# Semaphores around the spill of the convolved x rows to DRAM and their reload in the hybrid SSD/gMLP step

A Trainium2 kernel in raw Bass, reviewed for correctness before it was run.

## The reference

~~~python
import jax, jax.numpy as jnp
from jax import lax
import numpy as np
D_MODEL = 1024
BATCH = 1
SEQ = 128
DEPTH = 2
DEC_BATCH = 1
DEC_SEQ = 512
PAST_LEN = 128
GRID_W = 64
D_SSM = 1024
HEAD_DIM_SSM = 64
N_HEADS_SSM = D_SSM // HEAD_DIM_SSM
N_GROUPS_SSM = 4
D_STATE = 128
D_CONV = 5
SSD_CHUNK = 128
CONV_DIM = D_SSM + 2 * N_GROUPS_SSM * D_STATE
D_GMLP = 1024
N_GROUPS_GMLP = 8
GMLP_GROUP_DIM = D_GMLP // N_GROUPS_GMLP
GMLP_CHUNK = 128
IN_SIZES = (CONV_DIM, D_SSM, 2 * N_HEADS_SSM, D_GMLP, D_GMLP, D_GMLP, D_MODEL, D_MODEL)
D_IN = CONV_DIM + D_SSM + 2 * N_HEADS_SSM + 3 * D_GMLP + 2 * D_MODEL
EPS = 1e-6
kernel_name = 'hybrid_ssd_gmlp_diffusion_step'
def _split_points(sizes):
    pts, acc = [], 0
    for s in sizes[:-1]:
        acc += s
        pts.append(acc)
    return pts
def rms_norm(x, w):
    xf = x.astype(jnp.float32)
    y = xf * lax.rsqrt(jnp.mean(xf * xf, axis=-1, keepdims=True) + EPS)
    return (y * w.astype(jnp.float32)).astype(x.dtype)
def layer_norm(x, w, b):
    xf = x.astype(jnp.float32)
    mu = jnp.mean(xf, axis=-1, keepdims=True)
    xc = xf - mu
    y = xc * lax.rsqrt(jnp.mean(xc * xc, axis=-1, keepdims=True) + EPS)
    return (y * w.astype(jnp.float32) + b.astype(jnp.float32)).astype(x.dtype)
def _dwconv(x, w, b):
    y = lax.conv_general_dilated(x, w[:, None, :], window_strides=(1,), padding='SAME',
                                 dimension_numbers=('NWC', 'WIO', 'NWC'),
                                 feature_group_count=x.shape[-1])
    return y + b
def _grid_to_col_major(t, rows):
    b, l = t.shape[:2]
    rest = t.shape[2:]
    return t.reshape((b, rows, GRID_W) + rest).swapaxes(1, 2).reshape((b, l) + rest)
def _col_major_to_grid(t, rows):
    b, l = t.shape[:2]
    rest = t.shape[2:]
    return t.reshape((b, GRID_W, rows) + rest).swapaxes(1, 2).reshape((b, l) + rest)
def _segsum(a):
    cs = jnp.cumsum(a, axis=-1)
    diff = cs[..., :, None] - cs[..., None, :]
    t = a.shape[-1]
    mask = jnp.tril(jnp.ones((t, t), dtype=bool))
    return jnp.where(mask, diff, -jnp.inf)
def _ssd_scan(x, dt, a, b_mat, c_mat, h0):
    bsz, l, h, p = x.shape
    n = b_mat.shape[-1]
    rep = h // b_mat.shape[2]
    nc = l // SSD_CHUNK
    bh = jnp.repeat(b_mat, rep, axis=2).reshape(bsz, nc, SSD_CHUNK, h, n)
    chh = jnp.repeat(c_mat, rep, axis=2).reshape(bsz, nc, SSD_CHUNK, h, n)
    xc = (x * dt[..., None]).reshape(bsz, nc, SSD_CHUNK, h, p)
    a_dt = (dt * a).reshape(bsz, nc, SSD_CHUNK, h).transpose(0, 3, 1, 2)
    a_cum = jnp.cumsum(a_dt, axis=-1)
    lmat = jnp.exp(_segsum(a_dt))
    y_diag = jnp.einsum('bclhn,bcshn,bhcls,bcshp->bclhp', chh, bh, lmat, xc)
    decay_states = jnp.exp(a_cum[..., -1:] - a_cum)
    states = jnp.einsum('bcshn,bhcs,bcshp->bchpn', bh, decay_states, xc)
    states = jnp.concatenate([h0[:, None], states], axis=1)
    chunk_decay = jnp.exp(_segsum(jnp.pad(a_cum[..., -1], ((0, 0), (0, 0), (1, 0)))))
    new_states = jnp.einsum('bhzc,bchpn->bzhpn', chunk_decay, states)
    states_in, final = new_states[:, :-1], new_states[:, -1]
    y_off = jnp.einsum('bclhn,bchpn,bhcl->bclhp', chh, states_in, jnp.exp(a_cum))
    return (y_diag + y_off).reshape(bsz, l, h, p), final
def _ssd_branch(xbc_raw, dt_raw, z, h0, conv_w, conv_b, dt_bias, a_log, d_skip, ssm_norm_w, rows):
    col_major = rows is not None
    if col_major:
        xbc_raw = _grid_to_col_major(xbc_raw, rows)
        dt_raw = _grid_to_col_major(dt_raw, rows)
    xbc = jax.nn.silu(_dwconv(xbc_raw, conv_w, conv_b))
    bsz, l, _ = xbc.shape
    xs, bm, cm = jnp.split(xbc, [D_SSM, D_SSM + N_GROUPS_SSM * D_STATE], axis=-1)
    f32 = jnp.float32
    xs = xs.reshape(bsz, l, N_HEADS_SSM, HEAD_DIM_SSM).astype(f32)
    bm = bm.reshape(bsz, l, N_GROUPS_SSM, D_STATE).astype(f32)
    cm = cm.reshape(bsz, l, N_GROUPS_SSM, D_STATE).astype(f32)
    dt = jax.nn.softplus(dt_raw.astype(f32).reshape(bsz, l, 2, N_HEADS_SSM) + dt_bias.astype(f32))
    a = -jnp.exp(a_log.astype(f32))
    h0 = h0.astype(f32)
    y_f, h_f = _ssd_scan(xs, dt[:, :, 0], a[0], bm, cm, h0[:, 0])
    y_b, h_b = _ssd_scan(jnp.flip(xs, 1), jnp.flip(dt[:, :, 1], 1), a[1],
                         jnp.flip(bm, 1), jnp.flip(cm, 1), h0[:, 1])
    y = y_f + jnp.flip(y_b, 1) + d_skip.astype(f32)[:, None] * xs
    y = y.reshape(bsz, l, D_SSM).astype(z.dtype)
    if col_major:
        y = _col_major_to_grid(y, rows)
    y = rms_norm(y * jax.nn.silu(z), ssm_norm_w)
    return y, jnp.stack([h_f, h_b], axis=1)
def _gmlp_branch(u_raw, v_raw, z, ln_w, ln_b, w_sp, b_sp):
    u = jax.nn.gelu(u_raw)
    v = layer_norm(jax.nn.gelu(v_raw), ln_w, ln_b)
    bsz, l, _ = v.shape
    vg = v.reshape(bsz, l // GMLP_CHUNK, GMLP_CHUNK, N_GROUPS_GMLP, GMLP_GROUP_DIM)
    s = jnp.einsum('gts,bnsgc->bntgc', w_sp, vg) + b_sp.T[None, None, :, :, None]
    return u * s.reshape(bsz, l, D_GMLP) * jax.nn.silu(z)
def _layer(x, mod, h0, lw, rows):
    (w_in, norm_w, conv_w, conv_b, dt_bias, a_log, d_skip, ssm_norm_w, w_out_m,
     sgu_ln_w, sgu_ln_b, w_sp, b_sp, w_out_g, w_out) = lw
    shift, scale, gate = jnp.split(mod, 3, axis=-1)
    h = rms_norm(x, norm_w) * (1 + scale[:, None]) + shift[:, None]
    proj = h @ w_in
    xbc_raw, z_m, dt_raw, u_raw, v_raw, z_g, gl_m, gl_g = jnp.split(
        proj, _split_points(IN_SIZES), axis=-1)
    y_m, h_fin = _ssd_branch(xbc_raw, dt_raw, z_m, h0, conv_w, conv_b, dt_bias, a_log,
                             d_skip, ssm_norm_w, rows)
    y_g = _gmlp_branch(u_raw, v_raw, z_g, sgu_ln_w, sgu_ln_b, w_sp, b_sp)
    merged = jax.nn.sigmoid(gl_m) * (y_m @ w_out_m) + jax.nn.sigmoid(gl_g) * (y_g @ w_out_g)
    return x + gate[:, None] * (merged @ w_out), h_fin
def setup_inputs(seed: int = 0) -> dict:
    key = jax.random.key(seed)
    ks = jax.random.split(key, 24)
    nrm = jax.random.normal
    f32 = jnp.float32
    dt_lo = CONV_DIM + D_SSM
    dt_hi = dt_lo + 2 * N_HEADS_SSM
    w_in = nrm(ks[5], (DEPTH, D_MODEL, D_IN), f32) * D_MODEL ** -0.5
    w_in = w_in.at[:, :, dt_lo:dt_hi].multiply(0.1)
    dt_init = jnp.exp(jax.random.uniform(ks[8], (DEPTH, 2, N_HEADS_SSM), f32,
                                         np.log(1e-3), np.log(1e-1)))
    dt_bias = dt_init + jnp.log(-jnp.expm1(-dt_init))
    return {
        'x_prompt': nrm(ks[0], (BATCH, SEQ, D_MODEL), f32),
        'x_sample': nrm(ks[1], (DEC_BATCH, DEC_SEQ, D_MODEL), f32),
        'state_ssm': 0.5 * nrm(ks[2], (DEC_BATCH, DEPTH, 2, N_HEADS_SSM, HEAD_DIM_SSM, D_STATE), f32),
        'c': nrm(ks[3], (DEC_BATCH, D_MODEL), f32),
        'c_ctx': nrm(ks[4], (D_MODEL,), f32),
        'w_ada': nrm(ks[6], (DEPTH, D_MODEL, 3 * D_MODEL), f32) * 0.5 * D_MODEL ** -0.5,
        'b_ada': 0.01 * nrm(ks[7], (DEPTH, 3 * D_MODEL), f32),
        'norm_w': 1.0 + 0.1 * nrm(ks[9], (DEPTH, D_MODEL), f32),
        'w_in': w_in,
        'conv_w': nrm(ks[10], (DEPTH, D_CONV, CONV_DIM), f32) * D_CONV ** -0.5,
        'conv_b': 0.01 * nrm(ks[11], (DEPTH, CONV_DIM), f32),
        'dt_bias': dt_bias,
        'a_log': jnp.log(jax.random.uniform(ks[12], (DEPTH, 2, N_HEADS_SSM), f32, 1.0, 16.0)),
        'd_skip': 1.0 + 0.1 * nrm(ks[13], (DEPTH, N_HEADS_SSM), f32),
        'ssm_norm_w': 1.0 + 0.1 * nrm(ks[14], (DEPTH, D_SSM), f32),
        'w_out_m': nrm(ks[15], (DEPTH, D_SSM, D_MODEL), f32) * D_SSM ** -0.5,
        'sgu_ln_w': 1.0 + 0.1 * nrm(ks[16], (DEPTH, D_GMLP), f32),
        'sgu_ln_b': 0.1 * nrm(ks[17], (DEPTH, D_GMLP), f32),
        'w_sp': nrm(ks[18], (DEPTH, N_GROUPS_GMLP, GMLP_CHUNK, GMLP_CHUNK), f32) * GMLP_CHUNK ** -0.5,
        'b_sp': 1.0 + 0.1 * nrm(ks[19], (DEPTH, N_GROUPS_GMLP, GMLP_CHUNK), f32),
        'w_out_g': nrm(ks[20], (DEPTH, D_GMLP, D_MODEL), f32) * D_GMLP ** -0.5,
        'w_out': nrm(ks[21], (DEPTH, D_MODEL, D_MODEL), f32) * D_MODEL ** -0.5,
        'final_norm_w': 1.0 + 0.1 * nrm(ks[22], (D_MODEL,), f32),
    }
def reference(x_prompt, x_sample, state_ssm, c, c_ctx, w_ada, b_ada, norm_w, w_in, conv_w,
              conv_b, dt_bias, a_log, d_skip, ssm_norm_w, w_out_m, sgu_ln_w, sgu_ln_b,
              w_sp, b_sp, w_out_g, w_out, final_norm_w):
    rows = x_sample.shape[1] // GRID_W
    h_ctx = x_prompt
    h_lat = x_sample
    h0_ctx = jnp.zeros((x_prompt.shape[0], 2, N_HEADS_SSM, HEAD_DIM_SSM, D_STATE), jnp.float32)
    silu_c = jax.nn.silu(c)
    silu_cctx = jax.nn.silu(c_ctx)[None, :]
    ctx_states = []
    for i in range(DEPTH):
        lw = (w_in[i], norm_w[i], conv_w[i], conv_b[i], dt_bias[i], a_log[i], d_skip[i],
              ssm_norm_w[i], w_out_m[i], sgu_ln_w[i], sgu_ln_b[i], w_sp[i], b_sp[i],
              w_out_g[i], w_out[i])
        mod_ctx = silu_cctx @ w_ada[i] + b_ada[i]
        mod_lat = silu_c @ w_ada[i] + b_ada[i]
        h_ctx, st = _layer(h_ctx, mod_ctx, h0_ctx, lw, None)
        ctx_states.append(st.astype(x_prompt.dtype))
        h_lat, _ = _layer(h_lat, mod_lat, state_ssm[:, i], lw, rows if i % 2 == 1 else None)
    new_state_ssm = jnp.stack(ctx_states, axis=1)
    y_prompt = rms_norm(h_ctx, final_norm_w)
    y_sample = rms_norm(h_lat, final_norm_w)
    return (y_prompt, y_sample, new_state_ssm)
_drawn_inputs = setup_inputs
def setup_inputs(seed=0):
    import zlib
    import numpy as np
    out = dict(_drawn_inputs(seed))
    spreads = {}
    factors = {'conv_b': 2.886,
     'd_skip': 12.576,
     'sgu_ln_w': 5.518,
     'sgu_ln_b': 4.897,
     'b_sp': 5.325,
     'ssm_norm_w': 2.768}
    for name, (base, spread) in spreads.items():
        noise = np.random.default_rng([zlib.crc32(name.encode()), seed]).standard_normal(out[name].shape)
        drawn = base * np.exp(spread * noise) if base else spread * noise
        out[name] = __import__('jax').numpy.asarray(drawn.astype(out[name].dtype))
    for name, factor in factors.items():
        out[name] = (out[name] * factor).astype(out[name].dtype)
    return out
~~~

## The kernel before

This version failed with a semaphore race:

~~~text
SemaphoreRace: DVE (I-13995) waits for semaphore $220 xf_stored >= 32, which can be met by Activation (I-11771) (incremented it to 16), Activation (I-11772) (incremented it to 32) and also by Activation (I-11792) (incremented it to 48), Activation (I-11793) (incremented it to 64): on hardware the wait may pass after either.
~~~

Parts that the change does not touch are left out, as marked.

~~~python
from contextlib import ExitStack
import concourse.bass as bass
from concourse import mybir
P = 128
DEPTH, DM = 2, 1024
KC = DM // P
CTX, LAT = 128, 512
TOK = CTX + LAT
HALF = TOK // 2
GW, GH = 64, LAT // 64
NCH = TOK // P
NH, HD, NG = 16, 64, 4
HPG = NH // NG
GC = HPG * HD
TAPS = 5
PAD = TAPS // 2
CW = CTX + PAD + LAT
LAT0 = CTX + PAD
RAW = CW + 2 * PAD
PITCH = (RAW + 7) // 8 * 8
NCONV = 16
EPS = 1e-6
N_TILES = 1 + NCONV + 8 + 16 + 8 + 32 + 8
DT_AT = 1
LAST = ((0, 2), (2, 5))
V_AT = (2, 5, 8, 11, 14, 17, 20, 24)
CONV_AT = tuple(p for p in range(25) if p != DT_AT and p not in V_AT)
T_UZ, T_G, T_ZM, T_M, T_OUT = 25, 41, 57, 65, 81
RAWT, NRAW = 4, 2
DTG = 4
WQ = 4
# ... lines 32 to 47 left out
ALU = mybir.AluOpType
ACT = mybir.ActivationFunctionType
AXX = mybir.AxisListType.X
A_UNITS = [(c, g) for g in range(NG) for c in range(NCH)]
B_UNITS = [(c, g) for c in range(NCH) for g in range(NG)]
NU = len(A_UNITS)
A_AT = [(19 + a, 2) for a in range(7)] + [(26 + a // 3, 2 + 3 * (a % 3)) for a in range(14)]
X_AT = [(p + 2, 8 if p + 1 in V_AT else 5) for p in CONV_AT[8:]]
VT_AT = [(p + 1, 6 if p < RAWT else 3) for p in V_AT]
PBB_AT = (27, 8)
SP_AT = [(30, 4), (31, 4), (32, 4), (34, 4), (36, 4), (38, 4), (39, 6), (40, 6)]
B_AT = [divmod(8 * T_G + 6 * b, 8) for b in range(NU + 2)]
B_AT = [(T_G - 2, 4), (T_G - 1, 8)] + [(p, k + 1) for p, k in B_AT[2:]]
STANDS = sorted([(at, "a", n) for n, at in enumerate(A_AT)] + [(at, "x", n) for n, at in enumerate(X_AT)]
                + [(at, "v", n) for n, at in enumerate(VT_AT)] + [(PBB_AT, "pbb", 0)]
                + [(at, "sp", n) for n, at in enumerate(SP_AT)] + [(at, "b", n) for n, at in enumerate(B_AT)])
TPS = [(what, n) for at, what, n in STANDS if what in ("x", "v")]
def stands(p):
# ... lines 66 to 68 left out
JOBS_FIRST = [(0, q, h) for h in (0, 1) for q in (1, 0)]
NF = len(JOBS_FIRST)
JOBS_LATER = [(0, 2, 0), (0, 2, 1)] + [(1, q, h) for q in (1, 0, 2) for h in (0, 1)]
ADA_AT = [[T_ZM + n + 4 for n in range(5)] + [T_M + n + 1 for n in range(15)] + [T_OUT + n + 1 for n in range(4)],
          [T_M + n + 1 for n in range(8)]]
ADA_BASE = (0, 24)
JOB_AT = [{T_M: 1, T_M + 4: 2, T_M + 8: 3, T_M + 12: 4, T_OUT + 1: 5, T_OUT + 5: 6}, {T_M + 6: 7, T_M + 10: 8}]
# ... lines 76 to 82 left out
def order_dve():
# ... lines 84 to 89 left out
    for j, (p, k) in enumerate(SP_AT):
        out += [(8 * p + k + 4, "sp", j), (8 * p + k + 7, "yglo", j)]
    out += [(8 * p + k, "b", n) for n, (p, k) in enumerate(B_AT)]
    return [(what, n) for at, what, n in sorted(out)]
# ... lines 94 to 105 left out
def build(nc, xT, wts, wada, cT, bada, normw, finalw, ssmw, convw, dtb, alog, dskip, lnw, lnb,
          wsp, bsp, h0, yT, st_out, x_mid, cum_dram):
    ctx = ExitStack()
    mga_dram = nc.dram_tensor("mga_dram", (P, KC, TOK), F32, kind="Internal").ap()
    xf_dram = nc.dram_tensor("xf_dram", (P, KC, TOK), F32, kind="Internal").ap()
    ex_dram = nc.dram_tensor("ex_dram", (DEPTH, NG, 2, HPG, TOK), F32, kind="Internal").ap()
# ... lines 112 to 124 left out
    ACTB = KC * TOK * 4
# ... lines 126 to 156 left out
    cvt = place("cvt", [P, PITCH], r_t + 16 * PITCH)
    xo = place("xo", [P, 2, PITCH], r_t + 20 * PITCH)
    scp = place("scp", [P, KC, 32], r_t + 20 * PITCH)
    dmat = place("dmat", [P, 2, HPG, P], r_t)
# ... lines 161 to 193 left out
    ones = new("ones", [P, P])
    c_sb = new("c_sb", [P, KC, 2])
    sc = new("sc", [P, 2, KC, 2])
    mods = new("mods", [P, DEPTH * 3, 2, KC])
    amul = new("amul", [P, DEPTH, 2, KC])
    bada_sb = new("bada_sb", [P, DEPTH * 3, KC])
    normw_sb = new("normw_sb", [P, DEPTH, KC])
    finalw_sb = new("finalw_sb", [P, KC])
    ssmw_sb = new("ssmw_sb", [P, DEPTH, KC])
    convw_sb = new("convw_sb", [P, DEPTH, NCONV, TAPS + 1])
    dtb_sb = new("dtb_sb", [64, DEPTH])
    ea = new("ea", [32, DEPTH])
    ea_diag = new("ea_diag", [32, DEPTH, 32])
    ea_bc = new("ea_bc", [P, DEPTH, 32])
    dskip_sb = new("dskip_sb", [P, DEPTH, NH])
    lnw_sb = new("lnw_sb", [P, DEPTH, KC])
    bst = new("bst", [P, NCH, 12])
    mv = new("mv", [P, NCH, 2])
    rv = new("rv", [P, NCH, 1])
    rst = new("rst", [P, 2, NCH])
    eps_sb = new("eps_sb", [P, 1])
    warm = new("warm", [P, 1])
    job_sum = new("job_sum", [P, 2, 4])
    lnb_sb = new("lnb_sb", [P, KC])
    bsh = new("bsh", [P, RAWT, 2])
    sel = new("sel", [P, 32])
    acc = [ctx.enter_context(nc.psum_tensor(f"acc{i}", [P, 2, 512], F32)) for i in range(2)]
    X = [ctx.enter_context(nc.psum_tensor(f"X{i}", [P, 512], F32)) for i in range(4)]
    def sem(name):
        return ctx.enter_context(nc.semaphore(name))
    w_landed = [sem("w_landed0"), sem("w_landed1")]
    w_split, tile_done, w_go = sem("w_split"), sem("tile_done"), sem("w_go")
    acc_free = [sem("acc_free0"), sem("acc_free1")]
    consts_in, consts_made, x_in = sem("consts_in"), sem("consts_made"), sem("x_in")
    norm_in, x_half = sem("norm_in"), sem("x_half")
    x_stored, out_done, wsp_in = sem("x_stored"), sem("out_done"), sem("wsp_in")
    st_in, st_stored = sem("st_in"), sem("st_stored")
    ada_in = [sem("ada_in0"), sem("ada_in1")]
    ada_used, ada_mm = sem("ada_used"), sem("ada_mm")
    pre_in = [sem(f"pre_in{i}") for i in range(2 * NF)]
    row_mm, row_out, job_read = sem("row_mm"), sem("row_out"), sem("job_read")
    c_in, ct_ready, sc_ready = sem("c_in"), sem("ct_ready"), sem("sc_ready")
    sq_ready, sq_used, ssq_ready, stat_ready = sem("sq_ready"), sem("sq_used"), sem("ssq_ready"), sem("stat_ready")
    root_ready, rstd_ready, rbc_ready = sem("root_ready"), sem("rstd_ready"), sem("rbc_ready")
    hpre_ready, hhi_ready, h_ready = sem("hpre_ready"), sem("hhi_ready"), sem("h_ready")
    dte_arg, dte_ready = sem("dte_arg"), sem("dte_ready")
    dtu_ready, dtl_ready = sem("dtu_ready"), sem("dtl_ready")
    ea_ready, diag_ready, ea_mm = sem("ea_ready"), sem("diag_ready"), sem("ea_mm")
    tmT_ready, tm_ready, cum_mm = sem("tmT_ready"), sem("tm_ready"), sem("cum_mm")
    cum_stored, cum_in = sem("cum_stored"), [sem("cum_in0"), sem("cum_in1")]
    cumT_mm, cum_ready, ex_arg, ex_ready = sem("cumT_mm"), sem("cum_ready"), sem("ex_arg"), sem("ex_ready")
    pads_ready, cv_ready, cvt_ready, conv_done = sem("pads_ready"), sem("cv_ready"), sem("cvt_ready"), sem("conv_done")
    tp_ready, tp_out, ln_ready = sem("tp_ready"), sem("tp_out"), sem("ln_ready")
    bt_mm, bt_ready, xw_ready, s_mm, s_out = sem("bt_mm"), sem("bt_ready"), sem("xw_ready"), sem("s_mm"), sem("s_out")
    scan_done, vvar, vroot = sem("scan_done"), sem("vvar"), sem("vroot")
    fbg_ready, t_ready, d_ready, e_ready = sem("fbg_ready"), sem("t_ready"), sem("d_ready"), sem("e_ready")
    gm_ready, gb_ready = sem("gm_ready"), sem("gb_ready")
    m_ready, y_out = sem("m_ready"), sem("y_out")
    zt_ready = sem("zt_ready")
    pbb_mm, pbb_ready, sp_mm, sp_used = sem("pbb_mm"), sem("pbb_ready"), sem("sp_mm"), sem("sp_used")
    ya_ready, yghi_ready, yg_ready = sem("ya_ready"), sem("yghi_ready"), sem("yg_ready")
    y2_ready, ymhi_ready, ym_ready = sem("y2_ready"), sem("ymhi_ready"), sem("ym_ready")
    ry_ready, gt_ready, mg_ready, mhi_ready, mh_ready = sem("ry_ready"), sem("gt_ready"), sem("mg_ready"), sem("mhi_ready"), sem("mh_ready")
    amul_ready, rs_ready = sem("amul_ready"), sem("rs_ready")
    phi_ready, plo_ready, sh_ready = sem("phi_ready"), sem("plo_ready"), sem("sh_ready")
    part_ready, part_out, sum_ready = sem("part_ready"), sem("part_out"), sem("sum_ready")
    dtrow_ready, raw_ready = sem("dtrow_ready"), sem("raw_ready")
    sel_ready, vraw_ready, dtw_ready = sem("sel_ready"), sem("vraw_ready"), sem("dtw_ready")
    last_half, last_out = sem("last_half"), sem("last_out")
    exr_ready, ex_stored, ex_in = sem("exr_ready"), sem("ex_stored"), [sem("ex_in0"), sem("ex_in1")]
    xf_stored, xf_in = sem("xf_stored"), sem("xf_in")
    fin_ready, mga_in = sem("fin_ready"), sem("mga_in")
    mga_out = [sem("mga_out0"), sem("mga_out1")]
    s_act, s_dve, s_pool = sem("s_act"), sem("s_dve"), sem("s_pool")
    def ada_first(n):
        return ada_pre[:, n, :, :] if n < 4 * NF - 1 else ada_st[:, 0, :, :]
    def job_rows(n):
        return acc[n][:, 0, :] if n < 2 else X[2][:, :]
    def acc_of(t):
        return acc[t % 2]
    def f(ap):
        return ap.bitcast(F32)
    def chunk_off(c):
        return 0 if c == 0 else LAT0 + P * (c - 1)
    def xcols(pair, c):
        return pair[1][:, 0:P] if c == 0 else pair[0][:, P * (c - 1):P * c]
    def sq_base(n):
        return 7 * n - max(n - 1, 0) // 2
    def evacuated(eng, t):
        eng.wait_ge(acc_free[t % 2], t // 2 + 1)
    def halves(buf):
        return buf[:, 0:TOK].rearrange("p (b n) -> p b n", b=2)
    block = ctx.enter_context(nc.Block())
    @block.sync
    def _(sp):
        def weight(t, slot):
            src = wts[t // N_TILES * N_TILES + weight_at(t % N_TILES), :, :]
            sp.dma_start(w_st[:, slot, :], src).then_inc(w_landed[slot], 16)
        def ada(n):
            if n >= 2:
                sp.wait_ge(ada_used, n - 1)
            L, q, hf = JOBS_LATER[n // 4]
            sp.dma_start(ada_st[:, n % 2, :, :], wada[L, q, hf, n % 4, :, :, :]).then_inc(ada_in[n % 2], 16)
        def load_consts():
            for dst, src in ((convw_sb, convw), (dtb_sb, dtb), (ea, alog), (finalw_sb, finalw), (ssmw_sb, ssmw),
                             (dskip_sb, dskip), (lnw_sb, lnw)):
                dst = dst[0:32] if dst is dtb_sb else dst[:]
                sp.dma_start(dst, src).then_inc(consts_in, 16)
        sp.dma_start(c_sb[:, :, :], cT).then_inc(c_in, 16)
        sp.dma_start(xr[:, 0:KC // 2, :], xT[:, 0:KC // 2, :]).then_inc(x_half, 16)
        sp.dma_start(xr[:, KC // 2:KC, :], xT[:, KC // 2:KC, :]).then_inc(x_in, 16)
        sp.dma_start(bada_sb[:, :, :], bada).then_inc(norm_in, 16)
        sp.dma_start(normw_sb[:, :, :], normw).then_inc(norm_in, 16)
        for n in range(4 * NF):
            L, q, hf = JOBS_FIRST[n // 4]
            sp.dma_start(ada_first(n), wada[L, q, hf, n % 4, :, :, :]).then_inc(pre_in[n // 2], 16)
            if n in (7, 11):
                weight(n // 11, n // 11)
        load_consts()
        for t in range(2, DEPTH * N_TILES):
            L, p = divmod(t, N_TILES)
            sp.wait_ge(w_split, WQ * (t - 1))
            weight(t, t % 2)
            j = (p - T_G - 5) // 2
            if 0 <= j < KC and p == T_G + 2 * j + 5:
                evacuated(sp, L * N_TILES + T_G + 2 * j + 1)
                sp.dma_start(mga_dram[:, j, :], c_buf[(1, 4)[j % 2]][:, :]).then_inc(mga_out[j % 2], 16)
            if p == T_ZM + 1:
                sp.wait_ge(tile_done, L * N_TILES + T_ZM)
                sp.wait_ge(xf_stored, 32 * KC * (L + 1))
                for k in (slice(0, KC // 2), slice(KC // 2, KC)):
                    sp.dma_start(xf[:, k, :], xf_dram[:, k, :]).then_inc(xf_in, 16)
            if p == T_ZM + 5:
                sp.wait_ge(tile_done, L * N_TILES + T_ZM)
                for half in mga_out:
                    sp.wait_ge(half, 16 * KC // 2 * (L + 1))
                sp.dma_start(mga[:, :, :], mga_dram).then_inc(mga_in, 16)
            for i in range(len(ADA_AT[L])):
                if p == (ADA_AT[L][i - 2] + 3 if i >= 2 else T_ZM + 3):
                    if i == 0:
                        sp.wait_ge(y_out, NU * (L + 1))
                    ada(ADA_BASE[L] + i)
        for k in range(KC):
            sp.wait_ge(fin_ready, k + 1)
            sp.dma_start(yT[:, k, :], xr[:, k, :]).then_inc(out_done, 16)
        sp.wait_ge(out_done, 16 * KC)
        sp.wait_ge(st_stored, 32 * NG * DEPTH)
        sp.wait_ge(x_stored, 16)
    @block.gpsimd
    def _(pool):
        own = Chain(pool, s_pool)
        nc.gpsimd.memset(tri[:, :, :], 1.0)
        nc.gpsimd.memset(maskb[:, :], 1.0)
        nc.gpsimd.memset(ident[:, :], 0.0)
        nc.gpsimd.memset(ones[:, :], 1.0)
        own.link(nc.gpsimd.memset(eps_sb[:, :], EPS))
        for d in range(2):
            nc.gpsimd.affine_select(out=tri[:, d, :], in_=tri[:, d, :], compare_op=ALU.is_ge, fill=0.0,
                                    base=-d, pattern=[[1, P]], channel_multiplier=-1)
        nc.gpsimd.affine_select(out=maskb[:, :], in_=maskb[:, :], compare_op=ALU.is_ge, fill=0.0,
                                base=0, pattern=[[-1, P]], channel_multiplier=1)
        nc.gpsimd.affine_select(out=ident[:, :], in_=ident[:, :], compare_op=ALU.not_equal, fill=1.0,
                                base=0, pattern=[[-1, P]], channel_multiplier=1).then_inc(consts_made, 1)
        def quarter(slot, q):
            return slice(KC * P // WQ * q, KC * P // WQ * (q + 1))
        def split(slot, landed, done):
            pool.wait_ge(w_landed[slot], landed)
            if done is not None:
                pool.wait_ge(tile_done, done)
                pool.sem_inc(w_go, 1)
        def split_hi(slot, q):
            cols = quarter(slot, q)
            nc.gpsimd.tensor_copy(w_hi[:, slot, cols], w_st[:, slot, cols]).then_inc(s_pool, 1)
        def split_lo(slot, q, n):
            cols = quarter(slot, q)
            pool.wait_ge(s_pool, n)
            nc.gpsimd.tensor_tensor(w_lo[:, slot, cols], w_st[:, slot, cols], f(w_hi[:, slot, cols]),
                                    ALU.subtract).then_inc(w_split, 1)
        base = own.n
        for slot in range(2):
            split(slot, 16, None)
            split_hi(slot, 0)
            for q in range(WQ):
                if q + 1 < WQ:
                    split_hi(slot, q + 1)
                split_lo(slot, q, base + WQ * slot + q + 1)
        with pool.Fori(1, DEPTH * N_TILES // 2) as i:
            for slot in range(2):
                split(slot, 16 * i + 16, 2 * i + slot - 1)
                split_hi(slot, 0)
                for q in range(WQ):
                    if q + 1 < WQ:
                        split_hi(slot, q + 1)
                    split_lo(slot, q, 2 * WQ * i + (base + WQ * slot + q + 1))
    @block.tensor
    def _(pe):
        mm = nc.tensor.matmul
        def tile(t, hi, lo, ready=None, hooks=(), more=0):
            if t >= 2:
                pe.wait_ge(acc_free[t % 2], t // 2)
# ... lines 394 to 649 left out
        for L in range(DEPTH):
            T0 = L * N_TILES
            h = (h_hi, h_lo)
            def x_transposes(j):
                pe.wait_ge(conv_done, NCONV * L + 9 + j)
                transposes(lambda c: xo[:, j % 2, chunk_off(c):chunk_off(c) + P], 16 * L + tp_no("x", j))
            def v_transposes(j):
                if L > 0 and V_AT[j] < RAWT:
# ... lines 658 to 662 left out
            def stand(what, n):
                return lambda: {"a": lambda: a_burst(L, n), "x": lambda: x_transposes(n),
                                "v": lambda: v_transposes(n), "pbb": lambda: pbb_products(L),
                                "sp": lambda: spatial(L, n), "b": lambda: b_burst(L, n)}[what]()
            def within(p):
                return [(k, stand(what, n)) for k, what, n in stands(p)]
# ... lines 669 to 712 left out
    def _(act):
        own = Chain(act, s_act)
        A = nc.scalar.activation
# ... lines 716 to 768 left out
        for L in range(DEPTH):
# ... lines 770 to 780 left out
                A(dtx[:, 2, :, :], dtx[:, 1, :, :], ACT.Ln).then_inc(dtl_ready, 1)
            def raw_row(i):
                r = raw[:, i % 2, :]
                return r[:, PAD:PAD + CTX], r[:, PAD + LAT0:PAD + LAT0 + LAT]
            dt_row = c_buf[0][0:64, 0:CTX], c_buf[0][0:64, CTX:TOK]
            def dt_weights():
                t = T0 + DT_AT
                act.wait_ge(w_split, WQ * (t + 1))
                hi, lo = (w[:, t % 2, :].rearrange("p (k n) -> p k n", n=P) for w in (w_hi, w_lo))
                A(hi[:, :, 32:64], lo[:, :, 0:32], ACT.Copy).then_inc(dtw_ready, 1)
            if L == 0:
                act.wait_ge(job_read, 2)
                for k in range(KC // 2):
                    h_high(k)
                row_copy(2)
                dt_weights()
                row_copy(3)
                act.wait_ge(job_read, NF)
                for k in range(KC // 2, KC):
                    h_high(k)
                act.wait_ge(consts_in, 16 * 7)
                A(ea[:, :], ea[:, :], ACT.Exp).then_inc(ea_ready, 1)
            else:
                dt_weights()
                root(2 * L)
                rs_copy(2 * L)
                h_high(0)
                act.wait_ge(pads_ready, L + 1)
                def raw_conv(i, p):
                    evacuated(act, T0 + p)
                    for n, (dst, src) in enumerate(pieces(halves(c_buf[3 - p % 2]), *raw_row(i), L)):
                        last = A(dst, src, ACT.Identity, bias=bsh[:, p, min(n, 1):min(n, 1) + 1])
                    last.then_inc(raw_ready, 1)
                raw_conv(0, CONV_AT[0])
                evacuated(act, T0 + DT_AT)
                for n, (dst, src) in enumerate(pieces(halves(c_buf[2]), *dt_row, L, 64)):
                    last = A(dst, src, ACT.Identity, bias=bsh[0:64, DT_AT, min(n, 1):min(n, 1) + 1])
                last.then_inc(dtrow_ready, 1)
                for k in range(1, KC):
                    h_high(k)
            def a_copies(a):
                if a > 0:
                    c, g = A_UNITS[a - 1]
                    n = NU * L + a
                    act.wait_ge(s_mm, n)
                    cols = slice(g * GC, (g + 1) * GC)
                    if c == 0:
                        if g > 0 or L > 0:
                            act.wait_ge(st_stored, 32 * (NG * L + g))
                        A(ctx_st[:, :], X[3][:, :], ACT.Copy).then_inc(s_out, 1)
                        act.wait_ge(s_out, n)
                        for d in range(2):
                            act.dma_start(st_out[L, d, :, cols], ctx_st[:, d * GC:(d + 1) * GC])\
                                .then_inc(st_stored, 16)
                    else:
                        if c < NCH - 1:
                            last = A(states[2 * c][:, cols], X[3][:, 0:GC], ACT.Copy)
                        if c > 1:
                            last = A(states[2 * (c - 2) + 1][:, cols], X[3][:, GC:2 * GC], ACT.Copy)
                        last.then_inc(s_out, 1)
                if a < NU:
                    n = NU * L + a
                    act.wait_ge(bt_mm, n + 1)
                    if a >= 2:
                        act.wait_ge(s_mm, n - 1)
                    A(bt[:, a % 2, :], X[2][:, 0:P], ACT.Copy).then_inc(bt_ready, 1)
            def x_copy(j):
                if L > 0 and j == 0:
                    act.wait_ge(x_stored, 16)
                tp_copy(x_tok[:, :, P * j:P * (j + 1)], 16 * L + tp_no("x", j))
                act.dma_start(xf_dram[:, j, 0:CTX], xo[:, j % 2, 0:CTX]).then_inc(xf_stored, 16)
                act.dma_start(xf_dram[:, j, CTX:TOK], xo[:, j % 2, LAT0:LAT0 + LAT]).then_inc(xf_stored, 16)
            def v_copy(j):
                tp_copy(v_tok[:, j, :, :], 16 * L + tp_no("v", j))
            def conv_tanh(i):
                n = NCONV * L + i
                act.wait_ge(cv_ready, n + 1)
                if n > 0:
                    act.wait_ge(conv_done, n)
                A(cvt[:, 0:CW], cv[:, i % 2, 0:CW], ACT.Tanh).then_inc(cvt_ready, 1)
            def copies(p):
                for k, what, n in stands(p):
                    if what == "x":
                        x_copy(n)
                    elif what == "v":
                        v_copy(n)
                    elif what == "a":
                        a_copies(n)
            for p in range(T_UZ):
                t = T0 + p
                if L == 0 or p >= RAWT:
                    act.wait_ge(tile_done, t + 1)
                if p == DT_AT:
                    if L == 0:
                        for dst, src in pieces(acc_of(t), *dt_row, L, 64):
                            last = A(dst, src, ACT.Identity, bias=dtb_sb[0:64, L:L + 1])
                        free(t, last)
                        evacuated(act, t)
                        act.sem_inc(dtrow_ready, 1)
                        conv_tanh(0)
                        dt_exp()
                        dt_log()
                    continue
                if p in V_AT:
                    j = V_AT.index(p)
                    if j == 0:
                        act.wait_ge(tmT_ready, L + 1)
                    elif j > 1:
                        act.wait_ge(tp_ready, 16 * L + tp_no("v", j - 2))
                    if L > 0 and p < RAWT:
                        evacuated(act, t)
                        for v, cols in ((0, slice(0, CTX)), (1, slice(CTX, TOK))):
                            last = A(c_buf[j][:, cols], c_buf[3 - p % 2][:, cols], ACT.Gelu_apprx_tanh,
                                     bias=bsh[:, p, v:v + 1])
                        last.then_inc(vraw_ready, 1)
                    else:
                        free(t, A(halves(c_buf[j % 2]), acc_of(t)[:, :, 0:HALF], ACT.Gelu_apprx_tanh))
                    if L > 0 and j == 1:
                        conv_tanh(1)
                        dt_log()
                    if j > 0:
                        conv_tanh(CONV_AT.index(p - 1))
                    copies(p + 1)
                    continue
                i = CONV_AT.index(p)
                if L > 0 and i < NRAW:
                    if i == 1:
                        raw_conv(1, p)
                        conv_tanh(0)
                        dt_exp()
                        copies(p + 1)
                    continue
                if i >= 2:
                    act.wait_ge(cv_ready, NCONV * L + i - 1)
                else:
                    act.wait_ge(pads_ready, L + 1)
                for dst, src in pieces(acc_of(t), *raw_row(i), L):
                    last = A(dst, src, ACT.Copy)
                free(t, last)
                if i == (4, 5)[L]:
                    act.wait_ge(cum_ready, L + 1)
                    for d in range(2):
# ... lines 923 to 1072 left out
    def _(dve):
        own = Chain(dve, s_dve)
        TT, STT, TS = nc.vector.tensor_tensor, nc.vector.scalar_tensor_tensor, nc.vector.tensor_scalar
# ... lines 1076 to 1145 left out
        for L in range(DEPTH):
# ... lines 1147 to 1150 left out
            SEG = ((0, slice(0, CTX), X[1][:, 0:CTX]), (1, slice(CTX, TOK), X[0][:, 0:LAT]))
# ... lines 1152 to 1221 left out
                dve.wait_ge(dtl_ready, L + 1)
                own.link(nc.vector.reciprocal(u, u))
                own.link(TT(e, e, u, ALU.mult))
                own.link(TT(lu, lu, e, ALU.subtract))
                own.link(STT(out=tm[:, :, 0:32], in0=dtv, scalar=0.0, in1=lu, op0=ALU.max, op1=ALU.add))
                STT(out=tm[:, :, 32:64], in0=tm[:, :, 0:32], scalar=-1.0,
                    in1=ea_bc[:, L, :].unsqueeze(1).broadcast_to([P, NCH, 32]), op0=ALU.mult, op1=ALU.mult)\
                    .then_inc(tm_ready, 1)
            def decay_args():
                dve.wait_ge(cum_mm, L + 1)
                cf = X[3][:, 0:80].rearrange("p (c h) -> p c h", h=NH)
                eb = X[3][:, 80:160].rearrange("p (c h) -> p c h", h=NH)
                tot = X[3][:, 160:320].rearrange("p (c d h) -> p d c h", d=2, h=NH)
                TS(ncf[:, :, :], cf, -1.0, None, ALU.mult)
                nc.vector.tensor_copy(ebs[:, :, :], eb)
                nc.vector.tensor_copy(ex[:, 1, :, :], eb)
                nc.vector.tensor_copy(ex[:, 2, :, :], tot[:, 0])
                own.link(nc.vector.tensor_copy(ex[:, 3, :, :], tot[:, 1]))
                TT(ex[:, 0, :, :], ex[:, 2, :, :], ncf[:, :, :], ALU.add).then_inc(ex_arg, 1)
            def cum_rows():
                for at, sign in ((0, 1.0), (32, -1.0), (64, 1.0)):
                    rows = slice(at, at + NH)
                    TS(cum_t[rows, P:TOK], X[2][rows, :], sign, None, ALU.mult)
                    last = TS(cum_t[rows, 0:P], X[3][rows, 320:320 + P], sign, None, ALU.mult)
                last.then_inc(cum_ready, 1)
            def state_weights():
                dve.wait_ge(ex_ready, L + 1)
                for d in range(2):
                    last = TT(ex[:, d, :, :], ex[:, d, :, :], tm[:, :, NH * d:NH * (d + 1)], ALU.mult)
                own.link(last)
            def a_unit(a):
                c, g = A_UNITS[a]
                n = NU * L + a
                dve.wait_ge(tp_out, 16 * L + tp_no("x", 2 * g + 1))
                if a >= 2:
                    dve.wait_ge(s_mm, n - 1)
                xg = x_tok[:, c, g * GC:(g + 1) * GC].rearrange("p (h w) -> p h w", w=HD)
                for d in range(2):
                    last = TT(xw[:, a % 2, d, :, :], xg, per_head(ex[:, d, c, HPG * g:HPG * (g + 1)], HD), ALU.mult)
                last.then_inc(xw_ready, 1)
            if L == 0:
                dve.wait_ge(ea_ready, 1)
                for d in range(DEPTH):
                    last = TS(ea_diag[:, d, :], ident[0:32, 0:32], ea[:, d:d + 1], None, ALU.mult)
                last.then_inc(diag_ready, 1)
            for i in range(NCONV):
                ch = (i + 8) % NCONV
                if L > 0 and i < NRAW:
                    dve.wait_ge(raw_ready, NRAW * (L - 1) + i + 1)
                else:
                    evacuated(dve, T0 + CONV_AT[i])
                w = convw_sb[:, L, ch, :]
                r, o = raw[:, i % 2, :], cv[:, i % 2, 0:CW]
                own.link(TS(o, r[:, PAD:PAD + CW], w[:, PAD:PAD + 1], w[:, TAPS:TAPS + 1], ALU.mult, ALU.add))
                for tap in (0, 1, 3, 4):
                    ins = STT(out=o, in0=r[:, tap:tap + CW], scalar=w[:, tap:tap + 1], in1=o,
                              op0=ALU.mult, op1=ALU.add)
                    if tap < 4:
                        own.link(ins)
                    else:
                        ins.then_inc(cv_ready, 1)
                if L > 0 and i == 1:
                    dt_plus()
                dve.wait_ge(cvt_ready, NCONV * L + i + 1)
                if i < 8:
                    dst = bc[:, i, :]
                else:
                    dst = xo[:, i % 2, 0:CW]
                    if i >= 10:
                        dve.wait_ge(tp_ready, 16 * L + tp_no("x", i - 10))
                        dve.wait_ge(xf_stored, 32 * (KC * L + i - 9))
                STT(out=dst, in0=cvt[:, 0:CW], scalar=1.0, in1=cv[:, i % 2, 0:CW],
                    op0=ALU.add, op1=ALU.mult).then_inc(conv_done, 1)
                if i == 0:
                    dt_abs()
                    if L == 0:
                        dve.wait_ge(ea_mm, 1)
                        own.link(nc.vector.tensor_copy(ea_bc[:, :, :],
                                                       X[3][:, 0:32 * DEPTH].rearrange("p (l h) -> p l h", h=32)))
                if L == 0 and i == 0:
                    dt_plus()
                if i == L:
                    dt_finish()
                if i == (2, 3)[L]:
                    decay_args()
                    cum_rows()
                if i == (5, 6)[L]:
                    state_weights()
                for a in {10: (0, 1), 11: (2,), 12: (3,), 13: (4, 5), 14: (6,), 15: (7, 8)}.get(i, ()):
                    a_unit(a)
            def scan(n):
                i, d = divmod(n, 2)
                if n == 0:
                    dve.wait_ge(st_in, 32 * (L + 1))
                    dve.wait_ge(s_out, NU * (L + 1))
                if n >= 2:
                    own.wait()
                c = 1 + i if d == 0 else NCH - 1 - i
                frm = states[2 * (c - 1) + d]
                to = states[2 * c] if d == 0 else states[2 * (c - 2) + 1]
                own.link(TT(scan_tmp[:, :].rearrange("p (h w) -> p h w", w=HD),
                            frm[:, :].rearrange("p (h w) -> p h w", w=HD),
                            per_head(ex[:, 2 + d, c, :], HD), ALU.mult))
                ins = TT(to[:, :], to[:, :], scan_tmp[:, :], ALU.add)
                if n == 5:
                    ins.then_inc(scan_done, 1)
                else:
                    own.link(ins)
            def sgu(j):
                n = 8 * L + j
                dve.wait_ge(sp_mm, n + 1)
                if j == 0:
                    dve.wait_ge(ex_stored, 32 * (L + 1))
                else:
                    dve.wait_ge(yghi_ready, n)
                    dve.wait_ge(yg_ready, n)
                STT(out=c_buf[4][:, CTX:TOK].rearrange("p (c n) -> p c n", n=P),
                    in0=X[0][:, :].rearrange("p (c n) -> p c n", n=P), scalar=lnw_sb[:, L, j:j + 1],
                    in1=pbb[:, j, :].unsqueeze(1).broadcast_to([P, NCH - 1, P]), op0=ALU.mult, op1=ALU.add)
                STT(out=c_buf[4][:, 0:CTX], in0=X[1][:, 0:P], scalar=lnw_sb[:, L, j:j + 1], in1=pbb[:, j, :],
                    op0=ALU.mult, op1=ALU.add).then_inc(sp_used, 1)
                dve.wait_ge(sp_used, n + 1)
                own.wait()
                STT(out=c_buf[4][:, :], in0=c_buf[4][:, :], scalar=0.5, in1=uz[:, j, :],
                    op0=ALU.mult, op1=ALU.mult).then_inc(ya_ready, 1)
            def b_unit(b):
                if 1 <= b <= NU:
                    s = (b - 1) % 2
                    c, g = B_UNITS[b - 1]
                    dve.wait_ge(gb_ready, NU * L + b)
                    for h in range(HPG):
                        j = HPG * g + h
                        last = STT(out=gdt[:, s, h, :], in0=gm[:, s, 0, :], scalar=tm[:, c, j:j + 1],
                                   in1=gdt[:, s, h, :], op0=ALU.mult, op1=ALU.add)
                    own.link(last)
                    dve.wait_ge(e_ready, NU * L + b)
                    if b >= 3:
                        dve.wait_ge(fbg_ready, (NU + 2) * L + b)
                    TT(mmat[:, s, :, :], dmat[:, s, :, :], gdt[:, s, :, :], ALU.mult).then_inc(m_ready, 1)
                dve.wait_ge(fbg_ready, (NU + 2) * L + b + 1)
                if b < NU:
# ... lines 1363 to 1387 left out
            for what, n in order_dve():
# ... lines 1389 to 1416 left out
                elif what == "uz":
# ... lines 1418 to 1423 left out
                    own.mark(TT(uz[:, j, :], uz[:, j, :], c_buf[1][:, :], ALU.mult))
                elif what == "sp":
                    sgu(n)
                elif what == "yglo":
# ... lines 1428 to 1451 left out
            for j in range(8):
# ... lines 1453 to 1462 left out
                y = xf[:, j, :]
                dve.wait_ge(xf_in, 16 * (2 * L + j // 4 + 1))
                own.link(STT(out=y.rearrange("p (c n) -> p c n", n=P), in0=y.rearrange("p (c n) -> p c n", n=P),
                             scalar=dcol[:, j:j + 1], in1=x_tok[:, :, P * j:P * (j + 1)], op0=ALU.mult, op1=ALU.add))
# ... lines 1467 to 1572 left out
def kernel(**inputs):
# ... lines 1574 to 1613 left out
    aps = {k: nc.dram_tensor(f"in_{k}", v.shape, F32, kind="ExternalInput").ap() for k, v in ins.items()}
    yT = nc.dram_tensor("yT", (P, KC, TOK), F32, kind="ExternalOutput").ap()
    st = nc.dram_tensor("st", (DEPTH, 2, P, DM), F32, kind="ExternalOutput").ap()
    x_mid = nc.dram_tensor("x_mid", (P, KC, TOK), F32, kind="Internal").ap()
    cum_dram = nc.dram_tensor("cum_dram", (DEPTH, 2 * NH, TOK), F32, kind="Internal").ap()
# ... lines 1619 to 1624 left out
~~~

## The change

The convolved x rows pass through a two-slot buffer `xo`. ScalarE's queue stores them to `xf_dram`, and the sync queue later reloads them as `xf` for the skip term. The change replaces the single store counter by one semaphore per `xo` slot. VectorE's wait before overwriting a slot then counts only that slot's two stores, and the reload waits for both counters to reach the layer's total.

~~~diff
--- before.py
+++ after.py
@@ -260,9 +260,9 @@
     dtrow_ready, raw_ready = sem("dtrow_ready"), sem("raw_ready")
     sel_ready, vraw_ready, dtw_ready = sem("sel_ready"), sem("vraw_ready"), sem("dtw_ready")
     last_half, last_out = sem("last_half"), sem("last_out")
     exr_ready, ex_stored, ex_in = sem("exr_ready"), sem("ex_stored"), [sem("ex_in0"), sem("ex_in1")]
-    xf_stored, xf_in = sem("xf_stored"), sem("xf_in")
+    xf_stored, xf_in = [sem("xf_stored0"), sem("xf_stored1")], sem("xf_in")
     fin_ready, mga_in = sem("fin_ready"), sem("mga_in")
     mga_out = [sem("mga_out0"), sem("mga_out1")]
     s_act, s_dve, s_pool = sem("s_act"), sem("s_dve"), sem("s_pool")
     def ada_first(n):
@@ -319,9 +319,10 @@
                 evacuated(sp, L * N_TILES + T_G + 2 * j + 1)
                 sp.dma_start(mga_dram[:, j, :], c_buf[(1, 4)[j % 2]][:, :]).then_inc(mga_out[j % 2], 16)
             if p == T_ZM + 1:
                 sp.wait_ge(tile_done, L * N_TILES + T_ZM)
-                sp.wait_ge(xf_stored, 32 * KC * (L + 1))
+                for half in xf_stored:
+                    sp.wait_ge(half, 32 * KC // 2 * (L + 1))
                 for k in (slice(0, KC // 2), slice(KC // 2, KC)):
                     sp.dma_start(xf[:, k, :], xf_dram[:, k, :]).then_inc(xf_in, 16)
             if p == T_ZM + 5:
                 sp.wait_ge(tile_done, L * N_TILES + T_ZM)
@@ -847,10 +848,10 @@
             def x_copy(j):
                 if L > 0 and j == 0:
                     act.wait_ge(x_stored, 16)
                 tp_copy(x_tok[:, :, P * j:P * (j + 1)], 16 * L + tp_no("x", j))
-                act.dma_start(xf_dram[:, j, 0:CTX], xo[:, j % 2, 0:CTX]).then_inc(xf_stored, 16)
-                act.dma_start(xf_dram[:, j, CTX:TOK], xo[:, j % 2, LAT0:LAT0 + LAT]).then_inc(xf_stored, 16)
+                act.dma_start(xf_dram[:, j, 0:CTX], xo[:, j % 2, 0:CTX]).then_inc(xf_stored[j % 2], 16)
+                act.dma_start(xf_dram[:, j, CTX:TOK], xo[:, j % 2, LAT0:LAT0 + LAT]).then_inc(xf_stored[j % 2], 16)
             def v_copy(j):
                 tp_copy(v_tok[:, j, :, :], 16 * L + tp_no("v", j))
             def conv_tanh(i):
                 n = NCONV * L + i
@@ -1288,9 +1289,9 @@
                 else:
                     dst = xo[:, i % 2, 0:CW]
                     if i >= 10:
                         dve.wait_ge(tp_ready, 16 * L + tp_no("x", i - 10))
-                        dve.wait_ge(xf_stored, 32 * (KC * L + i - 9))
+                        dve.wait_ge(xf_stored[i % 2], 32 * (KC // 2 * L + (i - 10) // 2 + 1))
                 STT(out=dst, in0=cvt[:, 0:CW], scalar=1.0, in1=cv[:, i % 2, 0:CW],
                     op0=ALU.add, op1=ALU.mult).then_inc(conv_done, 1)
                 if i == 0:
                     dt_abs()
~~~

## The check

The check is the build for the chip, then a run in the instruction-level simulator with its race detector on. The run must end, and the outputs must be finite and agree with the reference within bounds. The ways it can end:

A. it passes
B. a data race: two accesses to the same memory (SBUF, PSUM or DRAM) that nothing orders, a PSUM bank conflict among them
C. a semaphore race: a wait that different increments can meet, or an increment or clear that is not ordered with a wait and can change what the wait sees
D. deadlock or hang: instructions wait on each other for ever, whether the build finds the cycle, the simulator stops, or the run times out
E. NaN or inf turns up in an output or on the way
F. wrong values: finite, but they differ from the reference by more than the check allows
G. a read of memory that was never written or still holds another tile's data, or an access out of bounds
H. the build refuses the kernel: no space, an operand or instruction that the hardware rules do not allow, or a check of the builder such as low-precision accumulation
I. the chip stops the program with an error

## The review, before the run

**Slot reuse, `xo[:, i % 2]`.** VectorE writes the slot at conv step i = 8 + j. PE transposes it and ScalarE's queue stores it with two DMAs of +16 on `xf_stored[j % 2]`.
- At i >= 10 the wait is `32 * (KC // 2 * L + (i - 10) // 2 + 1)`.
- For L=0, i=10..15 gives 32, 32, 64, 64, 96, 96. For L=1 it gives 160, 160, 192, 192, 224, 224.
- Row j = i - 10 has the same parity as i and is number (i - 10)//2 in its half, so the counts are exact.

**Can a later store meet that wait?** The next increment of the same semaphore is row i - 8. Its store follows `tp_copy`, which needs PE's transposes. Those wait for `conv_done >= NCONV * L + 9 + j`, which VectorE raises only after this wait. The reported race on `xf_stored` is therefore closed. Two DMAs under one full count of 32 are harmless.

**Reload wait.** `32 * KC // 2 * (L + 1)` parses as 128 * (L + 1), and each half receives 4 rows × 32 = 128 per layer. No deadlock follows from the counts. Layer 1's first stores depend on layer 1's convolution. That depends on layer 0's output, which uses `xf` loaded after this wait, so they cannot meet layer 0's wait. The same chain covers layer 1's writes at i = 8 and 9, which have no store wait of their own.

**Other uses of the name.** The declaration, both stores, the SP wait and the VectorE wait were all converted. One semaphore more is unlikely to exceed the 256 on the core, of which some are reserved.

**Other shared DMA counters in view.**
- `st_stored`: ScalarE waits before issuing the next pair. Safe.
- `consts_in`: the visible wait is for the full 16 * 7. Safe.
- `out_done`: the only visible wait is for all 16 * KC. Safe.
- `mga_out`, `ada_in` and `w_landed` are already split by slot.
- The initial x load uses `x_half` and `x_in`, one semaphore per half.

**Least trusted: `xf_in`.** SP issues two loads back to back:
`for k in (slice(0, KC // 2), slice(KC // 2, KC)): sp.dma_start(xf[:, k, :], xf_dram[:, k, :]).then_inc(xf_in, 16)`.
No wait stands between them. VectorE consumes with `dve.wait_ge(xf_in, 16 * (2 * L + j // 4 + 1))`.
- For L=0, j=0..3 the threshold is 16 and both loads may be in flight. The first load takes the count to 16 and the second to 32.
- Nothing shown orders the second load's increments after VectorE's wait. The second load needs nothing from VectorE that follows it.
- The Trainium skill's DMA page says that a DMA's engines add to its semaphore independently, and that two in-flight DMAs sharing one semaphore can satisfy a threshold before the first has fully landed. Issue order on one queue does not repair this.
- For example, 10 increments from the first load plus 6 from the second reach 16 while some rows of `xf[:, 0:4]` are stale.
- L=1 repeats this at threshold 48.
- j=4..7 wait for the layer's full count and are sound.

This is the pattern the detector rejected on `xf_stored`. There too the extra increments came from later DMAs on the same issuing queue, so FIFO issue was not accepted as ordering. `xf_in` is reached only near T_ZM, well after the first conv rows, so the earlier report would have hidden it. An earlier full-count wait on `xf_in` in the omitted lines would close it, but the `j // 4` threshold suggests that none exists.

**Values and build.** The arithmetic, shapes, tiles and PSUM use are unchanged by the diff. The stages after conv step 10, including aliases placed over `r_t`, were not covered by the earlier failing run and are partly hidden, so a data race there remains possible.

A 13%, B 8%, C 71%, D 3%, E 1%, F 2%, G 1%, H 1%, I 0%.

Forecast: C.

## The result

The version failed with a semaphore race.

~~~text
SemaphoreRace: DVE (I-14782) waits for semaphore $222 xf_in >= 16, which can be met by SP (I-309) (incremented it to 16) and also by SP (I-310) (incremented it to 32): on hardware the wait may pass after either.
~~~

## The repair

A later version passed the same check. Against the failing version:

~~~diff
--- before.py
+++ after.py
@@ -255,19 +255,19 @@
     y2_ready, ymhi_ready, ym_ready = sem("y2_ready"), sem("ymhi_ready"), sem("ym_ready")
     ry_ready, gt_ready, mg_ready, mhi_ready, mh_ready = sem("ry_ready"), sem("gt_ready"), sem("mg_ready"), sem("mhi_ready"), sem("mh_ready")
     amul_ready, rs_ready = sem("amul_ready"), sem("rs_ready")
     phi_ready, plo_ready, sh_ready = sem("phi_ready"), sem("plo_ready"), sem("sh_ready")
     part_ready, part_out, sum_ready = sem("part_ready"), sem("part_out"), sem("sum_ready")
     dtrow_ready, raw_ready = sem("dtrow_ready"), sem("raw_ready")
     sel_ready, vraw_ready, dtw_ready = sem("sel_ready"), sem("vraw_ready"), sem("dtw_ready")
     last_half, last_out = sem("last_half"), sem("last_out")
     exr_ready, ex_stored, ex_in = sem("exr_ready"), sem("ex_stored"), [sem("ex_in0"), sem("ex_in1")]
-    xf_stored, xf_in = [sem("xf_stored0"), sem("xf_stored1")], sem("xf_in")
+    xf_stored, xf_in = [sem("xf_stored0"), sem("xf_stored1")], [sem("xf_in0"), sem("xf_in1")]
     fin_ready, mga_in = sem("fin_ready"), sem("mga_in")
     mga_out = [sem("mga_out0"), sem("mga_out1")]
     s_act, s_dve, s_pool = sem("s_act"), sem("s_dve"), sem("s_pool")
     def ada_first(n):
         return ada_pre[:, n, :, :] if n < 4 * NF - 1 else ada_st[:, 0, :, :]
     def job_rows(n):
         return acc[n][:, 0, :] if n < 2 else X[2][:, :]
     def acc_of(t):
         return acc[t % 2]
@@ -316,20 +316,20 @@
             weight(t, t % 2)
             j = (p - T_G - 5) // 2
             if 0 <= j < KC and p == T_G + 2 * j + 5:
                 evacuated(sp, L * N_TILES + T_G + 2 * j + 1)
                 sp.dma_start(mga_dram[:, j, :], c_buf[(1, 4)[j % 2]][:, :]).then_inc(mga_out[j % 2], 16)
             if p == T_ZM + 1:
                 sp.wait_ge(tile_done, L * N_TILES + T_ZM)
                 for half in xf_stored:
                     sp.wait_ge(half, 32 * KC // 2 * (L + 1))
-                for k in (slice(0, KC // 2), slice(KC // 2, KC)):
-                    sp.dma_start(xf[:, k, :], xf_dram[:, k, :]).then_inc(xf_in, 16)
+                for i, k in enumerate((slice(0, KC // 2), slice(KC // 2, KC))):
+                    sp.dma_start(xf[:, k, :], xf_dram[:, k, :]).then_inc(xf_in[i], 16)
             if p == T_ZM + 5:
                 sp.wait_ge(tile_done, L * N_TILES + T_ZM)
                 for half in mga_out:
                     sp.wait_ge(half, 16 * KC // 2 * (L + 1))
                 sp.dma_start(mga[:, :, :], mga_dram).then_inc(mga_in, 16)
             for i in range(len(ADA_AT[L])):
                 if p == (ADA_AT[L][i - 2] + 3 if i >= 2 else T_ZM + 3):
                     if i == 0:
                         sp.wait_ge(y_out, NU * (L + 1))
@@ -1456,19 +1456,19 @@
                 dve.wait_ge(zt_ready, 16 * L + 8 + j + 1)
                 if j > 0:
                     dve.wait_ge(ymhi_ready, n)
                     dve.wait_ge(ym_ready, n)
                 else:
                     dve.wait_ge(mga_out[0], 16 * KC // 2 * (L + 1))
                 free(t, STT(out=halves(c_buf[1]), in0=halves(c_buf[0]), scalar=1.0,
                             in1=acc_of(t)[:, :, 0:HALF], op0=ALU.add, op1=ALU.mult))
                 y = xf[:, j, :]
-                dve.wait_ge(xf_in, 16 * (2 * L + j // 4 + 1))
+                dve.wait_ge(xf_in[2 * j // KC], 16 * (L + 1))
                 own.link(STT(out=y.rearrange("p (c n) -> p c n", n=P), in0=y.rearrange("p (c n) -> p c n", n=P),
                              scalar=dcol[:, j:j + 1], in1=x_tok[:, :, P * j:P * (j + 1)], op0=ALU.mult, op1=ALU.add))
                 evacuated(dve, t)
                 if L % 2 == 0:
                     z = c_buf[1][:, :]
                     STT(out=z, in0=y, scalar=0.5, in1=z, op0=ALU.mult, op1=ALU.mult).then_inc(y2_ready, 1)
                 else:
                     z = c_buf[1][:, 0:CTX]
                     STT(out=z, in0=y[:, 0:CTX], scalar=0.5, in1=z, op0=ALU.mult, op1=ALU.mult)
~~~

## Why

**The fault.** It lies in the reload of `xf`, on lines the change left alone. The sync queue issues two loads with no wait between them, and both count on one semaphore:

`for k in (slice(0, KC // 2), slice(KC // 2, KC)):`
`    sp.dma_start(xf[:, k, :], xf_dram[:, k, :]).then_inc(xf_in, 16)`

VectorE waits for them one half at a time:

`dve.wait_ge(xf_in, 16 * (2 * L + j // 4 + 1))`

**The arithmetic.** The threshold is 16 only when `2 * L + j // 4 + 1` is 1, so the reported wait belongs to L = 0 and j in 0..3. The first load of layer 0 takes the count from 0 to 16 and the second takes it from 16 to 32. These are the two SP increments in the message.

The second load does not depend on VectorE passing that wait, so both may be in flight while VectorE stands there. The value 16 was meant to say that `xf[:, 0:4, :]` has landed. It can also be made up partly of completions of the second load. Issue order on one queue does not repair this.

For j = 4..7 the threshold is the layer's full total, 32 for L = 0, which needs both loads complete. Layer 1 has the same weak wait at 48 for j = 0..3. The run stopped before reporting on it.

**Why it appeared now.** The version before the change had the same `xf_in` lines but was stopped earlier, at the `xf_stored` wait. With one `xf_stored` semaphore per `xo` slot, the run got past that wait and met the next instance of the pattern. The later version passes with the `xf_stored` lines unchanged, so that split was sound, only incomplete.

**The repair.** It consists of three edits, and all three are needed.
- The declaration makes `xf_in` a list of two semaphores.
- The SP loop counts load i on `xf_in[i]`.
- VectorE waits with `dve.wait_ge(xf_in[2 * j // KC], 16 * (L + 1))`. With KC = 8 the index is 0 for j = 0..3 and 1 for j = 4..7.

Each semaphore now gets 16 per layer. The threshold for layer 0 is 16, which only that half's own load can reach. For layer 1 it is 32, reached by the second load on the same semaphore.

Layer 1's loads cannot meet layer 0's wait. SP holds them behind `sp.wait_ge(half, 32 * KC // 2 * (L + 1))`, whose stores come from layer 1's convolution, and that needs layer 0's output.

This is a cure and not a silencing. The wait now names the transfer whose bytes VectorE reads, and the two loads may still overlap. No line of the repair is unrelated.

**What is not settled.** No run shows wrong values from this fault. The simulator stopped on the ordering rule, so nothing tells how often VectorE would in practice have read too early. A wait for the layer's full total, `16 * 2 * (L + 1)`, for every j should also remove the ambiguity, at the price of waiting for both halves (not run).

## On a chip

It could do harm on a chip: VectorE could read rows of `xf[:, 0:4, :]` that had not yet arrived and compute the skip term from old bytes, depending on timing. This rests on the Trainium skill's page "DMA: Bandwidth & Descriptors", which says that two DMAs in flight on one semaphore can satisfy a count before the first has fully landed, and reports stale reads from this on trn2. Harm from this kernel itself was not run.

## The review in hindsight

The review named the cause and chose the right letter. The deciding step was to leave the changed lines and apply the same test to the other DMA counters in view. It saw that `xf_in` serves two loads with "No wait stands between them", while VectorE's threshold for L = 0 and j = 0..3 is only half of the layer's total.

It then gave 16 and 32 for the two loads, which are the values in the message. It also read the earlier failure as evidence that the detector does not accept issue order on one queue as ordering, and it noted that the earlier stop would have hidden this wait.

Its check of the new `xf_stored` thresholds (32, 32, 64, 64, 96, 96 and then 160 to 224) is borne out, since those lines stand unchanged in the version that passes. The caveat about an earlier full-count wait in omitted lines was fair, and the result shows that none closed the race. No real flaw is found.

## What to carry to other kernels

When a race on one DMA counter is repaired, examine every other semaphore that several DMAs increment, because the first report can hide the same pattern further on. For each wait below the full total, ask whether a later DMA on that semaphore can already be in flight; being issued on the same queue does not order their completions. If it can, give each separately awaited transfer its own semaphore, or wait for the total of all that are in flight, and then ask the same question of the next transfer that counts on each semaphore.
